# A change to a kernel

A Trainium2 kernel in Tile. Each change is traced through the code before it is run; then its result is given, and at the end why.

## The inputs

From the reference program:

~~~python
D_MODEL = 1024
BATCH = 1
SEQ = 256
DEPTH = 2
GRID_W = 64
CTX_LEN = 256
ATTN_HEADS = 4
ATTN_HEAD_DIM = 64
ATTN_V_DIM = 2 * ATTN_HEAD_DIM
ATTN_WIDTH = ATTN_HEADS * ATTN_V_DIM
QK_WIDTH = ATTN_HEADS * 2 * ATTN_HEAD_DIM
POOL_WINDOWS = (2, 4, 8, 16)
POOL_WIDTH = D_MODEL // 4
POOL_GROUP = POOL_WIDTH // len(POOL_WINDOWS)
CONV_WIDTH = D_MODEL // 4
CONV_KERNEL = 31
CONV_PAD = CONV_KERNEL // 2
MIX_WIDTH = ATTN_WIDTH + POOL_WIDTH + CONV_WIDTH
IN_WIDTH = 2 * QK_WIDTH + ATTN_WIDTH + POOL_WIDTH + 2 * CONV_WIDTH
SPLITS = (QK_WIDTH, 2 * QK_WIDTH, 2 * QK_WIDTH + ATTN_WIDTH,
          2 * QK_WIDTH + ATTN_WIDTH + POOL_WIDTH,
          2 * QK_WIDTH + ATTN_WIDTH + POOL_WIDTH + CONV_WIDTH)
FFN_HIDDEN = ((8 * D_MODEL + 3 * 256 - 1) // (3 * 256)) * 256
ROPE_THETA = 10000.0
EPS = 1e-6
BLOCK_Q = 128
HEAD_DIM = 64
MLA_HEADS = D_MODEL // 2 // HEAD_DIM
MLA_NOPE = 64
MLA_ROPE = 32
MLA_QK = MLA_NOPE + MLA_ROPE
MLA_V = HEAD_DIM
Q_BLOCK = 128
def setup_inputs(seed=0):
    out = dict(first_inputs(seed))
    for name, value in second_inputs(seed + 1).items():
        if name != "x":
            out[name + "_2"] = value
    return out
def setup_inputs(seed=0):
    import zlib
    import numpy as np
    out = dict(_drawn_inputs(seed))
    spreads = {}
    factors = {'norm1_g': 6.968,
     'q_norm_g': 8.0,
     'k_norm_g': 8.0,
     'lambda_q1': 4.4,
     'lambda_k1': 7.047,
     'subln_g': 7.154,
     'pool_scale': 8.0,
     'conv_dw_b': 8.0,
     'conv_ln_g': 8.0,
     'conv_ln_b': 8.0,
     'norm2_g': 5.604,
     'attn_norm_2': 6.51,
     'g_cq_2': 8.0,
     'g_ckv_2': 8.0,
     'g_mla_q_2': 8.0,
     'g_mla_k_2': 8.0,
     'g_dil_q_2': 8.0,
     'g_dil_k_2': 8.0,
     'ffn_norm_2': 2.938,
     'conv_b_2': 6.028,
     'lambda_q2': 8.0}
    for name, (base, spread) in spreads.items():
        noise = np.random.default_rng([zlib.crc32(name.encode()), seed]).standard_normal(out[name].shape)
        drawn = base * np.exp(spread * noise) if base else spread * noise
        out[name] = __import__('jax').numpy.asarray(drawn.astype(out[name].dtype))
    for name, factor in factors.items():
        out[name] = (out[name] * factor).astype(out[name].dtype)
    return out
~~~

## The kernel

This version passes the check below. Parts that the changes do not touch are left out, as marked.

~~~python
import math
from contextlib import ExitStack, nullcontext
import numpy as np
import concourse.bass as bass
import concourse.tile as tile
from concourse import mybir
F32 = mybir.dt.float32
F32R = mybir.dt.float32r
BF16 = mybir.dt.bfloat16
I32 = mybir.dt.int32
AF = mybir.ActivationFunctionType
ALU = mybir.AluOpType
AX = mybir.AxisListType
PSUM = mybir.MemoryType.PSUM if hasattr(mybir, "MemoryType") else bass.MemoryType.PSUM
DRAM = bass.MemoryType.DRAM
P = 128
D = 1024
KD = D // P
SEQ = 256
DEPTH = 2
GRID_W = 64
H1, HD = 4, 64
FF = 2816
NF = FF // P
EPS = 1e-6
CONV_K = 31
CPAD = CONV_K // 2
MH, MQK, MNOPE, MROPE = 8, 96, 64, 32
QL, KVL = 384, 256
DH = 8
THETA = 10000.0
MAGIC = float(0x5F3759DF)
RND = float(1.5 * 2 ** 23)
NEG = -1.0e30
LAG = 2
TAPS = 1.4
C_ID, C_COS, C_SIN, C_INVF, C_SELC, C_SELB, NCONST = 0, 128, 256, 384, 400, 402, 402 + 256
def _bucket(rel):
    nb, n = 16, np.abs(rel)
    max_exact = nb // 2
    large = max_exact + (
        np.log(np.maximum(n, 1).astype(np.float32) / np.float32(max_exact)) / np.float32(math.log(1024 / max_exact))
        * np.float32(nb - max_exact)
    ).astype(np.int32)
    large = np.minimum(large, nb - 1)
    return (rel > 0).astype(np.int32) * nb + np.where(n < max_exact, n, large)
def _constants():
    k = np.zeros((P, NCONST), np.float32)
    k[:, C_ID:C_ID + P] = np.eye(P, dtype=np.float32)
    t = np.arange(SEQ)
    half = HD // 2
    inv = np.float32(THETA) ** (-np.arange(0, half, 2, dtype=np.float32) / np.float32(half))
    ang = np.concatenate(
        [(t // GRID_W).astype(np.float32)[:, None] * inv, (t % GRID_W).astype(np.float32)[:, None] * inv], axis=-1)
    cos, sin = np.cos(ang).astype(np.float32), np.sin(ang).astype(np.float32)
    ci = np.repeat(cos, 2, axis=1)
    si = np.stack([-sin, sin], axis=-1).reshape(SEQ, HD)
    for tt in range(2):
        k[:, C_COS + tt * HD:C_COS + (tt + 1) * HD] = ci[tt * P:(tt + 1) * P]
        k[:, C_SIN + tt * HD:C_SIN + (tt + 1) * HD] = si[tt * P:(tt + 1) * P]
    mh = MROPE // 2
    k[:, C_INVF:C_INVF + mh] = np.float32(THETA) ** (-np.arange(mh, dtype=np.float32) / np.float32(mh))
    for s in range(2):
        for r in (s, s + 2):
            k[r, C_SELC + s] = 1.0
            k[r, C_SELB + s * P:C_SELB + (s + 1) * P] = 1.0
    band = np.zeros((SEQ, 4, SEQ), np.float32)
    for g, w in enumerate((2, 4, 8, 16)):
# ... lines 69 to 77 left out
    one[32] = np.where(cnt > 0, np.log(np.maximum(cnt, 1)), NEG)
    return {"k_main": k, "k_band": band.reshape(2, P, 4 * SEQ), "k_one": one}
class _Space:
    pass
class _Kernel:
    def __init__(self, ctx, tc, io, out):
        self.tc, self.nc, self.io, self.out = tc, tc.nc, io, out
# ... lines 85 to 87 left out
        pool = lambda name, bufs, **kw: ctx.enter_context(tc.tile_pool(name=name, bufs=bufs, **kw))
# ... lines 89 to 104 left out
    def nm(self, s):
        self.n += 1
        return f"{s}{self.n}"
    def A8(self, shape, dt=F32):
        return self.big.tile(shape, dt, tag="A8", name=self.nm("a8_"))
    def S4(self, shape, dt=F32):
        return self.s4.tile(shape, dt, tag="S4", name=self.nm("s4_"))
    def S2(self, shape, dt=F32):
        return self.s2.tile(shape, dt, tag="S2", name=self.nm("s2_"))
    def sm(self, n, dt=F32):
        assert n <= 32
        t = self.small.tile([P, 32], dt, tag="sm", name=self.nm("sm_"))
        return t[:, :n]
    def bank(self, pool="aux"):
        return getattr(self, pool).tile([P, 512], F32, tag=pool, name=self.nm(f"{pool}_"))
    def dma(self, dst, src):
        last = self.last
        with self.tc.issue_after(last) if last is not None else nullcontext():
            i = self.nc.sync.dma_start(dst, src)
        self.last = getattr(i, "ins", i)
    def mm(self, o, lhsT, rhs, start=True, stop=True):
        self.nc.tensor.matmul(o, lhsT, rhs, start=start, stop=stop)
    def rstd(self, ss, n, inv_d):
        g = self.nc.gpsimd
        v, y = self.sm(n), self.sm(n)
        g.tensor_scalar(v, ss, float(inv_d), EPS, op0=ALU.mult, op1=ALU.add)
        g.tensor_tensor(y, v, self.mhalf[:, :n], op=ALU.pow)
        return y
    def rstd8(self, ss, n, inv_d, extra=1.0):
        v_ = self.nc.vector
        v, y, a = self.sm(n), self.sm(n), self.sm(n)
        v_.tensor_scalar(v, ss, float(inv_d), EPS, op0=ALU.mult, op1=ALU.add)
        v_.tensor_scalar(y.bitcast(I32), v.bitcast(I32), -0.5, MAGIC, op0=ALU.mult, op1=ALU.add)
        for it in range(3):
            v_.scalar_tensor_tensor(a, y, -0.5, y, op0=ALU.mult, op1=ALU.mult)
            v_.tensor_mul(a, a, v)
            v_.scalar_tensor_tensor(y, a, 1.5, y, op0=ALU.add, op1=ALU.mult)
        if extra != 1.0:
            v_.tensor_scalar(y, y, float(extra), None, op0=ALU.mult)
        return y
    def pop(self, n=1):
        for _ in range(min(n, len(self.later))):
            self.later.pop(0)()
    def flush(self):
        self.pop(len(self.later))
    def load(self, view, a, b):
        n = a * b
        raw = self.wraw.tile([P, 1024], F32, tag="raw", name=self.nm("raw_"))
        self.dma(raw[:, :n].rearrange("p (a b) -> p a b", a=a), view)
        return raw
    def piece(self, view, a, b):
        nc = self.nc
        n = a * b
        raw = self.load(view, a, b)
        hl = self.whl.tile([P, 2, 1024], F32R, tag="hl", name=self.nm("hl_"))
        nc.scalar.copy(hl[:, 0, :n], raw[:, :n])
        nc.vector.tensor_sub(hl[:, 1, :n], raw[:, :n], hl[:, 0, :n].bitcast(F32))
        hi = hl[:, 0, :n].rearrange("p (a b) -> p a b", a=a)
        lo = hl[:, 1, :n].rearrange("p (a b) -> p a b", a=a)
        return hi, lo
    def wview(self, w, k0, nk, c0, c1):
        return w[k0 * P:(k0 + nk) * P, c0:c1].rearrange("(k p) c -> p k c", p=P)
    def dense(self, stat, nk, w, c0, c1, toks, evac, splits=None, kpp=None, early=False):
        n = c1 - c0
        splits = splits or [(0, n)]
        kpp = kpp or max(1, 1024 // n)
        banks = {(t, j): self.bank("acc") for t in toks for j in range(len(splits))}
        for k0 in range(0, nk, kpp):
            kn = min(kpp, nk - k0)
            hi, lo = self.piece(self.wview(w, k0, kn, c0, c1), kn, n)
            for t in toks:
                for kk in range(kn):
                    k = k0 + kk
                    for j, (s0, s1) in enumerate(splits):
                        o = banks[t, j][:, :s1 - s0]
                        self.mm(o, stat(0, k, t), hi[:, kk, s0:s1], start=(k == 0), stop=False)
                        self.mm(o, stat(0, k, t), lo[:, kk, s0:s1], start=False, stop=False)
                        self.mm(o, stat(1, k, t), hi[:, kk, s0:s1], start=False, stop=(k == nk - 1))
                if early and k0 == 0:
                    self.flush()
                if k0 + kn == nk:
                    for j, (s0, s1) in enumerate(splits):
                        evac(t, j, banks[t, j][:, :s1 - s0])
            if k0 + kn < nk:
                self.pop(-(-len(self.later) * kpp // (nk - k0 - kn)))
            yield
    def transpose4(self, srcs, rows=P):
        b = self.bank()
        for j, s in enumerate(srcs):
            self.nc.tensor.transpose(b[:rows, j * P:(j + 1) * P], s, self.ident)
        return b[:rows, :len(srcs) * P].rearrange("p (j t) -> p j t", t=P)
    def setup(self):
        nc, io = self.nc, self.io
        km = self.cst.tile([P, NCONST], F32, tag="km", name="km")
        nc.scalar.dma_start(km, io["k_main"])
        rows = self.S2([16, P])
        self.dma(rows[0:8, :], io["c"].rearrange("o (k p) -> (o k) p", p=P))
        self.dma(rows[8:16, :], io["c_ctx"].rearrange("(k p) -> k p", p=P))
        self.ident = km[:, C_ID:C_ID + P]
        self.cosI = km[:, C_COS:C_COS + P].rearrange("p (t d) -> p t d", t=2)
        self.sinS = km[:, C_SIN:C_SIN + P].rearrange("p (t d) -> p t d", t=2)
        self.invf = km[:, C_INVF:C_INVF + 16]
        self.selc = km[0:4, C_SELC:C_SELC + 2]
        self.selb = [km[0:4, C_SELB + s * P:C_SELB + (s + 1) * P] for s in range(2)]
        self.mean_w = self.cst.tile([P, P], F32, tag="mean_w", name="mean_w")
        nc.gpsimd.memset(self.mean_w, 1.0 / 256.0)
        self.mean_c = self.mean_w[:, 0:1]
        self.ones = self.cst.tile([P, P], F32, tag="ones", name="ones")
        nc.gpsimd.memset(self.ones, 1.0)
        self.mhalf = self.cst.tile([P, 32], F32, tag="mhalf", name="mhalf")
        nc.gpsimd.memset(self.mhalf, -0.5)
        b = self.bank()
        nc.tensor.transpose(b[:, :16], rows, self.ident[:16, :16])
        cc, th, si = self.sm(16), self.sm(16), self.sm(16)
        nc.vector.tensor_copy(cc, b[:, :16])
        nc.scalar.activation(th, cc, AF.Tanh, scale=0.5)
        nc.vector.tensor_scalar(cc, cc, 0.5, None, op0=ALU.mult)
        nc.vector.scalar_tensor_tensor(si, th, 1.0, cc, op0=ALU.add, op1=ALU.mult)
        self.cs = self.cst.tile([P, KD, 4], F32R, tag="cs", name="cs")
        self.csf = self.cst.tile([P, KD, 2], F32, tag="csf", name="csf")
        v = si.rearrange("p (s k) -> p k s", s=2)
        nc.vector.tensor_copy(self.csf, v)
        nc.vector.tensor_copy(self.cs[:, :, 0:2], v)
        nc.vector.tensor_sub(self.cs[:, :, 2:4], v, self.cs[:, :, 0:2].bitcast(F32))
    def columns(self, items, tag):
        nc = self.nc
        n = max(r + ap.shape[0] for r, ap, _ in items)
        rows = self.setp.tile([n, P], F32, tag=f"rows{tag[:3]}", name=self.nm("rows"))
        if any(ap.shape[1] < P for _, ap, _ in items):
            nc.gpsimd.memset(rows, 0.0)
        for r, ap, c in items:
            self.dma(rows[r:r + ap.shape[0], c:c + ap.shape[1]], ap)
        def turn():
            b = self.bank()
            nc.tensor.transpose(b[:, :n], rows, self.ident[:n, :n])
            cols = self.lay.tile([P, n], F32, tag=tag, name=self.nm(tag))
            nc.vector.tensor_copy(cols, b[:, :n])
            return cols
        return turn
    def ada_bias(self, l, part, dst):
        self.dma(dst, self.io["b_mod"][l:l + 1, part * D:(part + 1) * D].partition_broadcast(P))
    def ada_rows_native(self, l, part):
        banks = [self.bank("acc") for _ in range(2)]
# ... lines 248 to 275 left out
    def ada_sums(self, l, part, streams):
        accs = {s: self.S4([P, D]) for s in streams}
        for k in range(KD):
            raw = self.load(self.wview(self.io["w_mod"][l], k, 1, part * D, (part + 1) * D), 1, D)
            for s in streams:
                c = self.csf[:, k, s:s + 1]
                if k == 0:
                    self.nc.vector.tensor_scalar(accs[s], raw, c, None, op0=ALU.mult)
                else:
                    self.nc.vector.scalar_tensor_tensor(accs[s], raw, c, accs[s], op0=ALU.mult, op1=ALU.add)
            yield
        self._accs = accs
    def rows_to_cols(self, dst, bcol):
        rows, sel = self._rows
        for n in range(2):
            b = self.bank()
            for j in range(4):
                self.mm(b[:, 2 * j:2 * j + 2], rows[n][:, j * P:(j + 1) * P], sel)
            self.nc.vector.tensor_tensor(
                dst[:, 4 * n:4 * n + 4, :], b[:, 0:8].rearrange("p (k s) -> p k s", s=2),
                bcol[:, 4 * n:4 * n + 4].unsqueeze(2).to_broadcast([P, 4, 2]), op=ALU.add)
    def sums_to_cols(self, dst, bcol):
        for s, acc in self._accs.items():
            b = self.bank()
            for j in range(KD):
                self.mm(b[:, j:j + 1], acc[:, j * P:(j + 1) * P], self.ones[:, 0:1])
            self.nc.vector.tensor_add(dst[:, :, s], b[:, 0:KD], bcol)
    def rows_to_gates(self, gates):
        rows, _ = self._rows
        for n in range(2):
            for s, g in enumerate(gates):
                b = self.bank()
                self.mm(b, self.selb[s], rows[n])
                self.nc.vector.tensor_add(g[:, n * 512:(n + 1) * 512], g[:, n * 512:(n + 1) * 512], b)
    def sums_to_gates(self, gates):
        for s, acc in self._accs.items():
            for n in range(2):
                b = self.bank()
                self.mm(b, self.ones, acc[:, n * 512:(n + 1) * 512])
                self.nc.vector.tensor_add(
                    gates[s][:, n * 512:(n + 1) * 512], gates[s][:, n * 512:(n + 1) * 512], b)
    def gate(self, l, part, slot):
        g = self.gatep.tile([P, D], F32, tag=f"gate{slot}", name=self.nm("gate"), bufs=1)
        self.ada_bias(l, part, g)
        return g
    def half_square(self, x, h, ss):
        junk = self.junkp.tile([P, 512], BF16, tag="junk", name=self.nm("jk"))
        self.nc.scalar.activation(
            junk, x[:, h * 512:(h + 1) * 512], AF.Square, scale=D ** -0.5, accum_out=ss[:, h:h + 1])
    def mean_square(self, x):
        ss = self.sm(2)
        for h in range(2):
            self.half_square(x, h, ss)
        return self.halves_rstd(ss)
    def halves_rstd(self, ss, y=None):
        g, v, y = self.nc.gpsimd, self.sm(1), self.sm(1) if y is None else y
        g.tensor_scalar(v, ss[:, 0:1], ss[:, 1:2], EPS, op0=ALU.add, op1=ALU.add)
        g.tensor_tensor(y, v, self.mhalf[:, :1], op=ALU.pow)
        return y
    def parts(self, T):
        if T > 256:
            return [self.A8([P, 4, T], F32R) for _ in range(2)]
        t = self.A8([P, 2, 4, T], F32R)
        return [t[:, 0], t[:, 1]]
    def norm_out(self, T):
        if T <= 256:
            ts = [self.A8([P, 2, 4, T], F32R) for _ in range(2)]
            return [[t[:, 0], t[:, 1]] for t in ts]
        return [[self.A8([P, 4, T], F32R) for _ in range(2)] for _ in range(2)]
    def norm_front(self, x):
        xs, r = self.S4([P, D]), self.mean_square(x)
        for h in range(2):
            cs = slice(h * 512, (h + 1) * 512)
            self.nc.vector.tensor_scalar(xs[:, cs], x[:, cs], r, None, op0=ALU.mult)
        return xs
    def norm_back(self, x, t, G, S, out, halves=(0, 1)):
        nc = self.nc
        i = t * P
        for h in halves:
# ... lines 355 to 362 left out
            else:
# ... lines 364 to 372 left out
                nc.vector.tensor_sub(lo, tmp, hi.bitcast(F32))
    def norm_T(self, res, toks, G, S, out, scaled=True):
        for t in toks:
            self.norm_back(self.norm_front(res(t)) if scaled else res(t), t, G, S, out)
    def norm_step(self, res, G, S, out):
        def done(t):
            xs = self.norm_front(res(t))
            self.later.append(lambda: self.norm_back(xs, t, G, S, out))
        return done
# ... lines 382 to 390 left out
        def products(dst, h, hi, lo, c0, c1):
            for j in range(2):
                o = dst[j][:, c0:c1]
                for kk in range(4):
                    wh, wl = hi[:, kk, j * P:(j + 1) * P], lo[:, kk, j * P:(j + 1) * P]
                    self.mm(o, wh, hT[0][h][:, kk, c0:c1], start=(h == 0 and kk == 0), stop=False)
                    self.mm(o, wh, hT[1][h][:, kk, c0:c1], start=False, stop=False)
                    self.mm(o, wl, hT[0][h][:, kk, c0:c1], start=False, stop=(h == 1 and kk == 3))
# ... lines 399 to 415 left out
    def glu(self, T):
        nc = self.nc
        def act(f, g, u, hi, lo):
            th = self.S2([P, T])
            nc.scalar.activation(th, g, AF.Tanh, scale=0.5)
            nc.vector.scalar_tensor_tensor(th, th, 1.0, g, op0=ALU.add, op1=ALU.mult)
            nc.vector.scalar_tensor_tensor(th, th, 0.5, u, op0=ALU.mult, op1=ALU.mult)
            nc.scalar.copy(hi, th)
            nc.vector.tensor_sub(lo, th, hi.bitcast(F32))
        return act
# ... lines 426 to 506 left out
    def setup1(self, l):
        nc, io = self.nc, self.io
        lam_init = 0.8 - 0.6 * math.exp(-0.3 * l)
        rows = lambda ap: ap.rearrange("(k p) -> k p", p=P)
        it, r, at = [], 0, {}
        for name, ap in (
            ("n1", rows(io["norm1_g"][l])), ("n2", rows(io["norm2_g"][l])), ("ps", rows(io["pool_scale"][l])),
            ("db", rows(io["conv_dw_b"][l])), ("lg", rows(io["conv_ln_g"][l])), ("lb", rows(io["conv_ln_b"][l])),
            ("dw", io["conv_dw_w"][l].rearrange("t (c p) -> (t c) p", p=P)), ("sg", io["subln_g"][l:l + 1, :]),
        ):
            it.append((r, ap, 0))
            at[name] = r
            r += ap.shape[0]
        for name in ("q_norm_g", "k_norm_g"):
            at[name] = r
            it.append((r, io[name][l:l + 1, :], 0))
            it.append((r, io[name][l:l + 1, :], HD))
            r += 1
        tcols = self.columns(it, f"c1_{l}")
        tbcol = self.columns([(0, rows(io["b_mod"][l]), 0)], f"cb_{l}")
        lay = lambda shape, tag: self.lay.tile(
            shape, F32, tag=tag if len(shape) == 4 and shape[1] == 2 or tag == "poolw" else f"{tag}{l}", name=f"{tag}{l}")
        gb = self.setp.tile([P, 6, HD], F32, tag="gb", name=self.nm("gb"))
        pw = lay([P, 2, P], "poolw")
        nc.gpsimd.memset(pw, 0.0)
        for j, name in enumerate(("q_norm_g", "k_norm_g", "lambda_q1", "lambda_q2", "lambda_k1", "lambda_k2")):
            self.dma(gb[:, j, :], io[name][l:l + 1, :].partition_broadcast(P))
        for g in range(4):
            o = (g % 2) * HD
            self.dma(pw[o:o + HD, g // 2, o:o + HD], io["pool_w"][l, g])
        S = _Space()
        def rest():
            cols, bcol = tcols(), tbcol()
            sg = lay([P, 1], "sg")
            nc.vector.tensor_scalar(sg, cols[:, at["sg"]:at["sg"] + 1], 1.0 - lam_init, None, op0=ALU.mult)
            ropeA, ropeB = lay([P, 2, 2, HD], "ropeA"), lay([P, 2, 2, HD], "ropeB")
            for j in range(2):
                for tt in range(2):
                    nc.vector.tensor_mul(ropeA[:, j, tt, :], self.cosI[:, tt, :], gb[:, j, :])
                    sv = self.sinS[:, tt, :].rearrange("p (i e) -> p i e", e=2)
                    gv = gb[:, j, :].rearrange("p (i e) -> p i e", e=2)
                    ov = ropeB[:, j, tt, :].rearrange("p (i e) -> p i e", e=2)
                    for e in range(2):
                        nc.vector.tensor_mul(ov[:, :, e], sv[:, :, e], gv[:, :, 1 - e])
            nc.vector.tensor_mul(gb[:, 2:4, :], gb[:, 2:4, :], gb[:, 4:6, :])
            lsum, lexp = self.sm(2), self.sm(2)
            nc.vector.tensor_reduce(lsum, gb[:, 2:4, :], AX.X, ALU.add)
            nc.scalar.activation(lexp, lsum, AF.Exp)
            nlam = lay([P, 1], "nlam")
            nc.vector.tensor_sub(nlam, lexp[:, 1:2], lexp[:, 0:1])
            nc.vector.tensor_scalar(nlam, nlam, -lam_init, None, op0=ALU.add)
            S.cols, S.bcol, S.sg, S.ropeA, S.ropeB, S.nlam = cols, bcol, sg, ropeA, ropeB, nlam
            S.col = lambda name, j=0: cols[:, at[name] + j:at[name] + j + 1]
            S.part = lambda p: bcol[:, p * KD:(p + 1) * KD]
        S.at, S.pw, S.rest = at, pw, rest
        S.mod = lay([P, 4, KD, 2], "mod")
        return S
    def modulation(self, S, l, which, gname):
        lay = lambda tag: self.lay.tile([P, 2, KD], F32, tag=f"{tag}{l}{which}", name=f"{tag}{l}{which}")
        G, Sv = lay("G"), lay("S")
        for s in range(2):
            self.nc.vector.scalar_tensor_tensor(
                G[:, s, :], S.mod[:, 2 * which + 1, :, s], 1.0, S.cols[:, S.at[gname]:S.at[gname] + KD],
                op0=ALU.add, op1=ALU.mult)
            self.nc.vector.tensor_copy(Sv[:, s, :], S.mod[:, 2 * which, :, s])
        return (lambda t: G[:, t // 2, :]), (lambda t: Sv[:, t // 2, :])
    def start(self):
        nc, io = self.nc, self.io
        rows = lambda ap: ap.rearrange("(k p) -> k p", p=P)
        cols = self.columns([(0, rows(io["norm1_g"][0]), 0), (KD, rows(io["b_mod"][0, 0:2 * D]), 0)], "c0_0")()
        nc.vector.tensor_scalar(cols[:, 2 * KD:], cols[:, 2 * KD:], 1.0, None, op0=ALU.add)
        res = [self.A8([P, 2, D]) for _ in range(2)]
        for t in range(4):
            nc.scalar.dma_start(res[t // 2][:, t % 2, :], io[("x", "ctx")[t // 2]][0, t % 2 * P:(t % 2 + 1) * P, :])
        xT = [self.A8([P, 4, 512]) for _ in range(2)]
        hT = self.norm_out(512)
        G = self.lay.tile([P, 2, KD], F32, tag="G00", name="G00")
        Sv = self.lay.tile([P, 2, KD], F32, tag="S00", name="S00")
        ps = self.bank("ob")
        banks = [[self.bank("acc") for _ in range(2)] for _ in range(2)]
        wm = io["w_mod"][0]
        def mod(c):
            rb, r = self.bank(), self.S2([4, 512])
            for half in range(2):
                hi, lo = self.piece(self.wview(wm, 4 * half, 4, D + c * 256, D + (c + 1) * 256), 4, 256)
                for kk in range(4):
                    k = 4 * half + kk
                    self.mm(rb[0:4, 0:256], self.cs[:, k, 0:4], hi[:, kk, :], start=(k == 0), stop=False)
                    self.mm(rb[0:2, 0:256], self.cs[:, k, 0:2], lo[:, kk, :], start=False, stop=(k == KD - 1))
            nc.scalar.copy(r[0:4, 0:256], rb[0:4, 0:256])
            for half in range(2):
                raw = self.load(self.wview(wm, 4 * half, 4, c * 256, (c + 1) * 256), 4, 256)
                raw = raw.rearrange("p (a b) -> p a b", a=4)
                for kk in range(4):
                    k = 4 * half + kk
                    self.mm(rb[0:2, 256:512], self.csf[:, k, :], raw[:, kk, :], start=(k == 0), stop=(k == KD - 1))
            nc.scalar.copy(r[0:2, 256:512], rb[0:2, 256:512])
            for j in range(2):
                k = 2 * c + j
                o = ps[:, 4 * k:4 * k + 4]
                self.mm(o[:, 0:2], r[0:4, j * P:(j + 1) * P], self.selc)
                nc.tensor.transpose(o[:, 2:4], r[0:2, 256 + j * P:256 + (j + 1) * P], self.ident[:2, :2])
                nc.vector.scalar_tensor_tensor(
                    G[:, :, k], o[:, 0:2], cols[:, 2 * KD + k:2 * KD + k + 1],
                    cols[:, k:k + 1].to_broadcast([P, 2]), op0=ALU.add, op1=ALU.mult)
                nc.vector.tensor_scalar(Sv[:, :, k], o[:, 2:4], cols[:, KD + k:KD + k + 1], None, op0=ALU.add)
        def turn():
            for t in range(4):
                x = res[t // 2][:, t % 2, :]
                nc.vector.tensor_scalar(x, x, self.mean_square(x), None, op0=ALU.mult)
                for h in range(2):
                    b = self.transpose4([x[:, (4 * h + j) * P:(4 * h + j + 1) * P] for j in range(4)])
                    dst = xT[h][:, :, t * P:(t + 1) * P]
                    if h == 0:
                        nc.vector.tensor_copy(dst, b)
                    else:
                        nc.scalar.copy(dst, b)
        def products(c):
            hi, lo = self.piece(self.wview(io["w_in"][0], 2 * c, 2, 1792, 2304), 2, 512)
            for j in range(2):
                k = 2 * c + j
                h, kk = k // 4, k % 4
                for s in range(2):
                    v = xT[h][:, kk, s * SEQ:(s + 1) * SEQ]
                    nc.vector.tensor_scalar(v, v, G[:, s, k:k + 1], Sv[:, s, k:k + 1], op0=ALU.mult, op1=ALU.add)
                nc.scalar.copy(hT[0][h][:, kk, :], xT[h][:, kk, :])
                nc.vector.tensor_sub(hT[1][h][:, kk, :], xT[h][:, kk, :], hT[0][h][:, kk, :].bitcast(F32))
                for ab in range(2):
                    for ct in range(2):
                        o, w = banks[ab][ct], slice(ab * 256 + ct * P, ab * 256 + (ct + 1) * P)
                        self.mm(o, hi[:, j, w], hT[0][h][:, kk, :], start=(k == 0), stop=False)
                        self.mm(o, hi[:, j, w], hT[1][h][:, kk, :], start=False, stop=False)
                        self.mm(o, lo[:, j, w], hT[0][h][:, kk, :], start=False, stop=(k == KD - 1))
        mod(0)
        turn()
        mod(1)
        products(0)
        S = self.setup1(0)
        mod(2)
        products(1)
        mod(3)
        products(2)
        products(3)
        S.rest()
        self.conv_room(2)
        for ct in range(2):
            self.conv_gate(ct, banks[0][ct], banks[1][ct], 512, 2)
        return S, hT
    def qk_chunk(self, S, which, stat, w_in, toks, dstT, rq, gname):
        nc = self.nc
        nt = len(toks)
        s = self.A8([P, nt, 512]) if nt > 2 else self.S4([P, nt, 512])
        ssq = self.sm(32)
        def evac(t, j, b):
            nc.scalar.copy(s[:, t, :], b)
            sq = self.S2([P, 512])
            nc.scalar.activation(sq, b, AF.Square)
            nc.vector.tensor_reduce(ssq[:, t * 8:(t + 1) * 8], sq.rearrange("p (g d) -> p g d", d=HD), AX.X, ALU.add)
        def rope(t):
            sv = s[:, t, :].rearrange("p (g d) -> p g d", d=HD)
            tmp = self.S2([P, 8, HD])
            s4 = sv.rearrange("p g (i e) -> p g i e", e=2)
            t4 = tmp.rearrange("p g (i e) -> p g i e", e=2)
            B4 = S.ropeB[:, which, t, :].rearrange("p (i e) -> p i e", e=2)
            for e in range(2):
                nc.vector.tensor_mul(
                    t4[:, :, :, e], s4[:, :, :, 1 - e], B4[:, :, e].unsqueeze(1).to_broadcast([P, 8, 32]))
            nc.vector.tensor_mul(sv, sv, S.ropeA[:, which, t, :].unsqueeze(1).to_broadcast([P, 8, HD]))
            nc.vector.tensor_add(sv, sv, tmp)
        def finish(t):
            if t < 2:
                rope(t)
            if which == 1:
                sv = s[:, t, :].rearrange("p (g d) -> p g d", d=HD)
                nc.vector.tensor_mul(
                    sv, sv, self.rk[:, t * 8:(t + 1) * 8].unsqueeze(2).to_broadcast([P, 8, HD]))
        def turn(t):
            b2 = self.transpose4([s[:, t, j * P:(j + 1) * P] for j in range(4)])
            d = dstT[:, :, t * P:(t + 1) * P]
            if t < 2:
                nc.scalar.copy(d, b2)
            else:
                nc.scalar.activation(d, b2, AF.Identity, scale=S.col(gname))
# ... lines 690 to 703 left out
        def mms(o, t, k, hi, lo, start, stop):
            self.mm(o, mstat(0, k, t), hi, start=start, stop=False)
            self.mm(o, mstat(0, k, t), lo, start=False, stop=False)
            self.mm(o, mstat(1, k, t), hi, start=False, stop=stop)
# ... lines 708 to 748 left out
    def layer1(self, l, S, xin, hT):
        nc, io = self.nc, self.io
# ... lines 751 to 753 left out
        TQ = len(q_toks) * P
# ... lines 755 to 765 left out
        for kt in range(2):
            self.dma(band[:, kt], io["k_band"][kt].rearrange("p (g t) -> p g t", g=4))
        qT = self.A8([P, H1, TQ])
        kT = self.A8([P, H1, 512])
        rq = self.lay.tile([P, 4, 8], F32, tag=f"rq{l}", name=f"rq{l}")
        def main():
            yield from self.qk_chunk(S, 0, stat, w_in, q_toks, qT, rq, "q_norm_g")
            yield from self.qk_chunk(S, 1, stat, w_in, kv_toks, kT, rq, "k_norm_g")
            yield from self.pool_mix(S, stat, w_in, q_toks, band, mB)
            v.append(self.A8([P, 4, 512]))
            yield from self.dense(
                stat, KD, w_in, 1024, 1536, kv_toks, lambda t, j, b: nc.scalar.copy(v[0][:, t, :], b))
# ... lines 778 to 782 left out
        mstat = lambda hl, k, t: (mA if k < 4 else mB)[hl][:, k % 4, t * P:(t + 1) * P]
        res = {}
        def add(gts):
            def evac(t, n, b):
                cs = slice(n * 512, (n + 1) * 512)
                tmp = self.S2([P, 512])
                nc.vector.tensor_mul(tmp, b, gts[t // 2][:, cs])
                r = res[t // 2][:, t % 2, cs]
                nc.vector.tensor_add(r, r, tmp)
            return evac
        hT2 = None
        if not last:
            gates = [self.gate(l, 2, s) for s in streams]
            def side():
                yield from self.ada_rows_parts(l, 2)
                self.rows_to_gates(gates)
                for p, d in ((3, 2), (4, 3)):
                    yield from self.ada_rows_parts(l, p)
                    self.rows_to_cols(S.mod[:, d], S.part(p))
            rf = lambda t: res[t // 2][:, t % 2, :]
            out = self.out_proj(mstat, io["w_out"][l], TQ, add(gates), lambda t: done(t))
            def side_all():
                yield from side()
                for _ in range(2):
                    next(out)
                    yield
            self.weave(self.diff_attention(S, qT, kT, v, rq, q_toks, mA, LAG), side_all(), 26 / 17)
            for s, name in enumerate(("x", "ctx")):
                res[s] = self.reload(name)
            G2, S2 = self.modulation(S, l, 1, "n2")
            hT2 = self.norm_out(512)
# ... lines 814 to 835 left out
            def done_ffn(t):
                if t == 0:
                    end["hT"] = self.norm_out(512)
                    end["step"] = self.norm_step(rf, *self.modulation(nxt[0], l + 1, 0, "n1"), end["hT"])
                end["step"](t)
            self.weave(
                self.ffn_wide(hT2, io["w_ffn_in"][l], io["w_ffn_out"][l], self.glu(512), add(g2), done_ffn),
                side2(), 0.85)
            return nxt[0], res[0], end["hT"]
        res[0] = xin
        nc.gpsimd.memset(S.mod[:, 2:4, :, 1], 0.0)
        G2, S2 = self.modulation(S, l, 1, "n2")
# ... lines 848 to 856 left out
        def side3():
            yield from self.ada_sums(l, 5, [0])
            self.sums_to_gates(g2)
            bias.extend(self.dil_bias())
            nxt.append(self.prepare2(0))
            yield
            yield
            nxt[0].rest()
# ... lines 865 to 869 left out
    def reload(self, name):
        r = self.A8([P, 2, D])
        for tt in range(2):
            self.dma(r[:, tt, :], self.io[name][0, tt * P:(tt + 1) * P, :])
        return r
    def weave(self, main, side, rate):
        due = 0.0
        for _ in main:
            due += rate
            while due >= 1.0:
                due -= 1.0
                next(side, None)
        for _ in side:
            pass
# ... lines 884 to 888 left out
            def average(gp):
                pb = self.bank()
                for g in range(2):
                    for kt in range(2):
                        self.mm(pb[:, g * 256:(g + 1) * 256], u[:, kt, gp * P:(gp + 1) * P],
                                band[:, kt, 2 * gp + g, :], start=(kt == 0), stop=(kt == 1))
                nc.scalar.copy(pT[0:64, gp, :], pb[0:64, 0:256])
                nc.scalar.copy(pT[64:128, gp, :], pb[64:128, 256:512])
            def mix(gp):
                yb = self.bank()
                self.mm(yb[:, 0:256], S.pw[:, gp, :], pT[:, gp, :])
                hi, lo = (mB[q][:, gp, s * 256:(s + 1) * 256] for q in range(2))
                nc.scalar.activation(hi, yb[:, 0:256], AF.Identity, scale=S.col("ps", gp))
                nc.vector.scalar_tensor_tensor(
                    lo, yb[:, 0:256], S.col("ps", gp), hi.bitcast(F32), op0=ALU.mult, op1=ALU.subtract)
# ... lines 904 to 924 left out
    def conv_room(self, ns):
        nc = self.nc
        self.up = up = self.conv.tile([P, 2, ns, SEQ + 2 * CPAD], F32, tag="up", name=self.nm("up"))
        nc.gpsimd.memset(up[:, :, :, 0:CPAD], 0.0)
        nc.gpsimd.memset(up[:, :, :, CPAD + SEQ:], 0.0)
    def conv_gate(self, ct, a, b, T, ns):
        th = self.S2([P, T])
        self.nc.scalar.activation(th, b[:, :T], AF.Tanh, scale=0.5)
        self.nc.vector.scalar_tensor_tensor(
            self.up[:, ct, :, CPAD:CPAD + SEQ], th.rearrange("p (s t) -> p s t", s=ns), 1.0,
            a[:, :T].rearrange("p (s t) -> p s t", s=ns), op0=ALU.add, op1=ALU.mult)
# ... lines 936 to 997 left out
    def diff_attention(self, S, qT, kT, v, rq, toks, mA, lag):
# ... lines 999 to 1001 left out
        def front(h, t):
# ... lines 1003 to 1009 left out
            for c in range(2):
                sb = self.bank()
                rows = slice(c * HD, (c + 1) * HD)
                self.mm(sb[:, :nk * P], qT[rows, h, t * P:(t + 1) * P], kT[rows, h, k0:k0 + nk * P])
                r = rq[:, t, 2 * h + c:2 * h + c + 1]
                nc.vector.tensor_reduce(mx[:, c:c + 1], sb[:, :nk * P], AX.X, ALU.max)
# ... lines 1016 to 1022 left out
        def back(h, t, p):
            kt = keys(t)
            if h == 0:
                obank[t] = self.bank("ob")
            tb = self.transpose4([p[:, 0, j * P:(j + 1) * P] for j in range(len(kt))])
            aT = self.S2([P, len(kt), P])
            nc.scalar.copy(aT, tb)
            for j in range(len(kt)):
                self.mm(obank[t][:, h * P:(h + 1) * P], aT[:, j, :], v[:, kt[j], h * P:(h + 1) * P],
                        start=(j == 0), stop=(j == len(kt) - 1))
            if h == H1 - 1:
                norm(t)
# ... lines 1035 to 1044 left out
            def turn():
                tb = self.transpose4([on[:, i, :] for i in range(H1)])
                hi, lo = (mA[q][:, :, t * P:(t + 1) * P] for q in range(2))
                nc.scalar.activation(hi, tb, AF.Identity, scale=S.sg)
                nc.vector.scalar_tensor_tensor(lo, tb, S.sg, hi.bitcast(F32), op0=ALU.mult, op1=ALU.subtract)
# ... lines 1050 to 1062 left out
    def setup2(self):
        nc, io = self.nc, self.io
        pr = self.small.tile([2, P], I32, tag="posr", name="posr", bufs=1)
        self.dma(pr, io["positions_2"].rearrange("o (t p) -> (o t) p", p=P))
        rb = self.small.tile([33, 8], F32, tag="relb", name="relb", bufs=1)
        self.dma(rb[0:32, :], io["rel_bias_2"])
        two = self.S4([33, 2, 511])
        oh, bv = two[:, 0, :], two[0:8, 1, :]
        self.dma(oh, io["k_one"])
        yield
        yield
        prf = self.small.tile([2, P], F32, tag="posf", name="posf", bufs=1)
# ... lines 1075 to 1094 left out
        nc.vector.tensor_scalar(ang, ang, lim, -lim, op0=ALU.min, op1=ALU.max)
        half = self.sm(1)
        nc.vector.memset(half, math.pi / 2)
        self.mcos = self.lay.tile([P, 2, 16], F32, tag="mcos", name="mcos")
        self.msin = self.lay.tile([P, 2, 16], F32, tag="msin", name="msin")
        a3 = ang.rearrange("p (t i) -> p t i", t=2)
        nc.scalar.activation(self.msin, a3, AF.Sin)
        nc.vector.scalar_tensor_tensor(ang, ang, -1.0, ang, op0=ALU.mult, op1=ALU.max)
        nc.scalar.activation(self.mcos, a3, AF.Sin, scale=-1.0, bias=half)
        nc.vector.memset(rb[32:33, :], 1.0)
        b = self.bank()
# ... lines 1106 to 1109 left out
        dr = self.dram.tile([8, P, 511], F32, tag="dbias", name="dbias")
        nc.scalar.dma_start(dr, bv.unsqueeze(1).to_broadcast([8, P, 511]))
        self.dr = dr
    def dil_bias(self):
        out = []
        a = self.dr[:, :, :]
        for qt in range(2):
            t = self.A8([P, DH, SEQ])
            src = bass.AP(tensor=a.tensor, offset=a.offset + 255 - qt * P, ap=[[510, P], [P * 511, DH], [1, SEQ]])
            self.dma(t, src)
            out.append(t)
        return out
    def prepare2(self, l):
        nc, io = self.nc, self.io
        rows = lambda ap: ap.rearrange("(k p) -> k p", p=P)
        at, it, r = {}, [], 0
        for name, ap in (
            ("an", rows(io["attn_norm_2"][l])), ("fn", rows(io["ffn_norm_2"][l])), ("cq", rows(io["g_cq_2"][l])),
            ("ckv", rows(io["g_ckv_2"][l])), ("cb", rows(io["conv_b_2"][l])), ("w0", rows(io["conv_w_2"][l, 0])),
            ("mq", io["g_mla_q_2"][l:l + 1, 0:MNOPE]), ("mk", io["g_mla_k_2"][l:l + 1, 0:MNOPE]),
        ):
# ... lines 1131 to 1133 left out
        for name in ("g_dil_q_2", "g_dil_k_2"):
            at[name] = r
            it += [(r, io[name][l:l + 1, :], 0), (r, io[name][l:l + 1, :], HD)]
            r += 1
        ta = self.columns(it, f"c2a_{l}")
        tb = self.columns([(0, rows(io["conv_w_2"][l, 1]), 0), (44, rows(io["conv_w_2"][l, 2]), 0)], f"c2b_{l}")
        gb = self.setp.tile([P, 2, MROPE], F32, tag="gb2", name=self.nm("gb"))
        for j, name in enumerate(("g_mla_q_2", "g_mla_k_2")):
            self.dma(gb[:, j, :], io[name][l:l + 1, MNOPE:MQK].partition_broadcast(P))
        S = _Space()
        def rest():
            ca, cb = ta(), tb()
            lay = lambda shape, tag: self.lay.tile(shape, F32, tag=f"{tag}{l}", name=f"{tag}{l}")
            S.cols = lambda name, n: ca[:, at[name]:at[name] + n]
            S.col = lambda name, j=0: ca[:, at[name] + j:at[name] + j + 1]
            S.wc = lambda t, f: (
# ... lines 1150 to 1166 left out
    def norm2(self, xres, space, end):
        ss = {}
        def done(t, n):
            if not end:
                end["hT"], end["rs"] = self.norm_out(SEQ), {}
            gain = space().cols("an", KD)
            x = xres[:, t, :]
            if n == 0:
                ss[t] = self.sm(2)
            self.half_square(x, n, ss[t])
            if n == 1:
                name = self.nm("rs")
                end["rs"][t] = self.halves_rstd(ss[t], self.lay.tile([P, 1], F32, tag=name, name=name))
            self.later.append(lambda: self.norm_back(x, t, lambda t: gain, None, end["hT"], (n,)))
        return done
    def layer2(self, l, S, xres, bias, begin):
        nc, io = self.nc, self.io
# ... lines 1184 to 1187 left out
        lay = lambda shape, tag: self.lay.tile(shape, F32, tag=f"{tag}{l}", name=f"{tag}{l}")
        def rope(x, which, t, heads):
            tmp = self.S2([P, heads, MROPE])
            for e in range(2):
                sl, so = slice(e * 16, (e + 1) * 16), slice((1 - e) * 16, (2 - e) * 16)
                nc.vector.tensor_mul(
                    tmp[:, :, sl], x[:, :, so], rB[:, which, t, sl].unsqueeze(1).to_broadcast([P, heads, 16]))
            nc.vector.tensor_mul(x, x, rA[:, which, t, :].unsqueeze(1).to_broadcast([P, heads, MROPE]))
            nc.vector.tensor_add(x, x, tmp)
        res = lambda t: xres[:, t, :]
        stat = lambda hl, k, t: hT[hl][k // 4][:, k % 4, t * P:(t + 1) * P]
        w_in = io["w_in_2"][l]
# ... lines 1200 to 1203 left out
        def square(b, t, n, out):
            jk = self.junkp.tile([P, 512], BF16, tag="junk", name=self.nm("jk"))
            nc.scalar.activation(jk[:, :n], b, AF.Square, scale=rs[t], accum_out=out)
        latT = [self.A8([P, 5, SEQ], F32R) for _ in range(2)]
        def turn_latent(t, q, j0, j1, g):
            for j in range(j0, j1):
                v = lat[t][:, j * P:(j + 1) * P]
                nc.vector.tensor_scalar(v, v, rl[t][q], None, op0=ALU.mult)
            b = self.transpose4([lat[t][:, j * P:(j + 1) * P] for j in range(j0, j1)])
            for j in range(j0, j1):
                hi, lo = (latT[x][:, j, t * P:(t + 1) * P] for x in range(2))
                gc = col(g, j - j0)
                nc.scalar.activation(hi, b[:, j - j0, :], AF.Identity, scale=gc)
                nc.vector.scalar_tensor_tensor(
                    lo, b[:, j - j0, :], gc, hi.bitcast(F32), op0=ALU.mult, op1=ALU.subtract)
        rl = {t: {} for t in toks}
        def ev_cq(t, j, b):
            nc.scalar.activation(lat[t][:, 0:QL], b, AF.Identity, scale=rs[t])
            square(b, t, QL, ms[t][:, 0:1])
            rl[t][0] = self.rstd(ms[t][:, 0:1], 1, 1.0 / QL)
            self.later.append(lambda: turn_latent(t, 0, 0, 3, "cq"))
        def ev_ckv(t, j, b):
            nc.scalar.activation(lat[t][:, QL:], b, AF.Identity, scale=rs[t])
            square(b[:, 0:KVL], t, KVL, ms[t][:, 1:2])
            square(b[:, KVL:], t, MROPE, skr[t])
            rl[t][1] = self.rstd(ms[t][:, 1:2], 1, 1.0 / KVL)
            self.later.append(lambda: turn_latent(t, 1, 3, 5, "ckv"))
            rope(lat[t][:, QL + KVL:].unsqueeze(1), 1, t, 1)
# ... lines 1232 to 1247 left out
                def turn():
                    b2 = self.transpose4([s[:, j * P:(j + 1) * P] for j in range(4)])
                    d = dstT[:, :, t * P:(t + 1) * P]
                    if which == 0:
                        nc.scalar.copy(d, b2)
                    else:
                        nc.scalar.activation(d, b2, AF.Identity, scale=dgain)
# ... lines 1255 to 1262 left out
        def ev_q(t, j, b):
# ... lines 1264 to 1275 left out
            def turn(g):
                b2 = self.transpose4([qs[t][:, 4 * g + i, :] for i in range(4)], rows=MQK)
                nc.scalar.copy(qT[0:MQK, 4 * g:4 * g + 4, t * P:(t + 1) * P], b2)
            for g in range(2):
                self.later.append(lambda g=g: turn(g))
        def ev_kv(t, j, b):
# ... lines 1282 to 1302 left out
            def turn(g):
                b2 = self.transpose4([ks[t][:, 4 * g + i, :] for i in range(4)], rows=MQK)
                nc.scalar.activation(
                    kT[0:MQK, 4 * g:4 * g + 4, t * P:(t + 1) * P], b2, AF.Identity, scale=kgain[0:MQK])
            for g in range(2):
                self.later.append(lambda g=g: turn(g))
        def drain(g):
            for _ in g:
                pass
        drain(self.dense(stat, KD, w_in, 0, QL, toks, ev_cq, kpp=2))
        drain(self.dense(stat, KD, w_in, QL, base, toks, ev_ckv, kpp=2))
# ... lines 1314 to 1369 left out
                def turn():
                    tb = self.transpose4([on[:, j * P:(j + 1) * P] for j in range(4)])
                    hi, lo = (mix[q][:, 4 * vi:4 * vi + 4, t * P:(t + 1) * P] for q in range(2))
                    nc.scalar.copy(hi, tb)
                    nc.vector.tensor_sub(lo, tb, hi.bitcast(F32))
                    turned.append(t)
# ... lines 1376 to 1388 left out
        def main():
            yield from attention(
                lambda h, t: qT[0:MQK, h, t * P:(t + 1) * P], lambda h: kT[0:MQK, h, :], mrq, None, 0)
            yield from attention(
                lambda h, t: dqT[sl(h), h // 2, t * P:(t + 1) * P], lambda h: dkT[sl(h), h // 2, :], drq,
                lambda h, t: bias[t][:, h, :], 1)
        def ev_add(t, n, b):
            cs = slice(n * 512, (n + 1) * 512)
            nc.vector.tensor_add(res(t)[:, cs], res(t)[:, cs], b)
        out = self.out_proj(lambda hl, k, t: mix[hl][:, k, t * P:(t + 1) * P],
                            io["w_out_2"][l], SEQ, ev_add, lambda t: done(t), first=0)
        def side():
            yield from dil_chunk(1, base + 512, dkT)
            self.flush()
            yield from self.dense(
                stat, KD, w_in, base + 1024, base + 1536, toks,
                lambda t, j, b: nc.scalar.activation(vv[:, 1, t, :], b, AF.Identity, scale=rs[t]))
            while len(turned) < 2:
                yield
            for _ in range(4):
                next(out)
                yield
                yield
        self.weave(main(), side(), 1.2)
        hT2 = self.norm_out(SEQ)
        done = self.norm_step(res, lambda t: S.cols("fn", KD), None, hT2)
        drain(out)
        self.flush()
        nxt, end = [], {}
        def side2():
            if not last:
                yield
                yield
                nxt.append(self.prepare2(l + 1))
                yield
                yield
                nxt[0].rest()
# ... lines 1426 to 1429 left out
    def run(self):
        self.setup()
        S, hT = self.start()
        S, x, hT = self.layer1(0, S, None, hT)
        self.store = lambda t, n: self.nc.sync.dma_start(
            self.out[0, t * P:(t + 1) * P, n * 512:(n + 1) * 512], x[:, t, n * 512:(n + 1) * 512])
        S, bias, begin = self.layer1(1, S, x, hT)
        for l in range(DEPTH):
            S, begin = self.layer2(l, S, x, bias, begin)
_INS = [
    "x", "c", "ctx", "c_ctx", "w_mod", "b_mod", "norm1_g", "w_in", "q_norm_g", "k_norm_g", "lambda_q1", "lambda_k1",
    "lambda_q2", "lambda_k2", "subln_g", "pool_w", "pool_scale", "conv_dw_w", "conv_dw_b", "conv_ln_g", "conv_ln_b",
    "w_out", "norm2_g", "w_ffn_in", "w_ffn_out", "positions_2", "rel_bias_2", "attn_norm_2", "w_in_2", "g_cq_2",
# ... lines 1443 to 1445 left out
def kernel(**inputs):
# ... lines 1447 to 1449 left out
    arrays, io = {}, {}
# ... lines 1451 to 1454 left out
    for full, a in arrays.items():
        io[full[3:-5]] = nc.dram_tensor(full, a.shape, mybir.dt.from_np(a.dtype), kind="ExternalInput").ap()
    out = nc.dram_tensor("out_0_dram", (1, SEQ, D), F32, kind="ExternalOutput").ap()
    with tile.TileContext(nc) as tc:
        with ExitStack() as ctx:
            _Kernel(ctx, tc, io, out).run()
    r = run_bass_kernel_spmd(nc, [arrays], core_ids=[0])
    return r.results[0]["out_0_dram"]
~~~

## The check

Each version is built for the chip and then run in the instruction-level simulator with its race detector on. The run must end, and the outputs must be finite and agree with the reference within bounds. A version can fail by a data race, a semaphore race, a deadlock, NaN or inf, wrong values, a read of memory that it has not written, or a refusal by the build. The simulator fills memory that was never written with NaN and refuses most reads of bytes that still belong to an earlier tile. Tile gives a tile its slot at its first write; tiles of one tag take their slots in the order in which the code first writes them, while other ready work may be reordered; a deadlock over slots is found when the kernel is built. The race detector takes semaphore waits and drains, with what follows from them, as order. Queue order serves between TensorE's matmuls and transposes, except in the row-tile case below; on another engine it does not order a compute instruction's write after an earlier compute instruction's read, whatever the distance. It also counts as data races, when nothing orders them, two engines on one PSUM bank and 32-partition quadrant, reads included; two matmuls from different row tiles of one tiling mode into one bank and quadrant; and two Pool instructions in which different Q7 cores both read or both write the same 16 partitions, the cores being counted from each operand's start partition. A wait on an engine's compute instruction covers its earlier compute instructions. Most reads of SBUF or PSUM bytes last written under another tensor's name are refused, padding included.

## Change 1, to the kernel above

~~~diff
--- before.py
+++ after.py
@@ -34,7 +34,7 @@
 NEG = -1.0e30
 LAG = 2
 TAPS = 1.4
-C_ID, C_COS, C_SIN, C_INVF, C_SELC, C_SELB, NCONST = 0, 128, 256, 384, 400, 402, 402 + 256
+C_ID, C_SELC, C_COS, C_SIN, C_INVF, C_SELB, NCONST = 0, 128, 130, 258, 386, 402, 402 + 256
 def _bucket(rel):
     nb, n = 16, np.abs(rel)
     max_exact = nb // 2
@@ -196,10 +196,11 @@
     def setup(self):
         nc, io = self.nc, self.io
         km = self.cst.tile([P, NCONST], F32, tag="km", name="km")
-        nc.scalar.dma_start(km, io["k_main"])
+        nc.scalar.dma_start(km[:, :C_COS], io["k_main"][:, :C_COS])
         rows = self.S2([16, P])
         self.dma(rows[0:8, :], io["c"].rearrange("o (k p) -> (o k) p", p=P))
         self.dma(rows[8:16, :], io["c_ctx"].rearrange("(k p) -> k p", p=P))
+        self.late = lambda: nc.scalar.dma_start(km[:, C_COS:], io["k_main"][:, C_COS:])
         self.ident = km[:, C_ID:C_ID + P]
         self.cosI = km[:, C_COS:C_COS + P].rearrange("p (t d) -> p t d", t=2)
         self.sinS = km[:, C_SIN:C_SIN + P].rearrange("p (t d) -> p t d", t=2)
@@ -573,11 +574,9 @@
     def start(self):
         nc, io = self.nc, self.io
         rows = lambda ap: ap.rearrange("(k p) -> k p", p=P)
-        cols = self.columns([(0, rows(io["norm1_g"][0]), 0), (KD, rows(io["b_mod"][0, 0:2 * D]), 0)], "c0_0")()
-        nc.vector.tensor_scalar(cols[:, 2 * KD:], cols[:, 2 * KD:], 1.0, None, op0=ALU.add)
         res = [self.A8([P, 2, D]) for _ in range(2)]
-        for t in range(4):
-            nc.scalar.dma_start(res[t // 2][:, t % 2, :], io[("x", "ctx")[t // 2]][0, t % 2 * P:(t % 2 + 1) * P, :])
+        def xload(t):
+            self.dma(res[t // 2][:, t % 2, :], io[("x", "ctx")[t // 2]][0, t % 2 * P:(t % 2 + 1) * P, :])
         xT = [self.A8([P, 4, 512]) for _ in range(2)]
         hT = self.norm_out(512)
         G = self.lay.tile([P, 2, KD], F32, tag="G00", name="G00")
@@ -586,6 +585,7 @@
         banks = [[self.bank("acc") for _ in range(2)] for _ in range(2)]
         wm = io["w_mod"][0]
         def mod(c):
+            nonlocal cols
             rb, r = self.bank(), self.S2([4, 512])
             for half in range(2):
                 hi, lo = self.piece(self.wview(wm, 4 * half, 4, D + c * 256, D + (c + 1) * 256), 4, 256)
@@ -594,13 +594,22 @@
                     self.mm(rb[0:4, 0:256], self.cs[:, k, 0:4], hi[:, kk, :], start=(k == 0), stop=False)
                     self.mm(rb[0:2, 0:256], self.cs[:, k, 0:2], lo[:, kk, :], start=False, stop=(k == KD - 1))
             nc.scalar.copy(r[0:4, 0:256], rb[0:4, 0:256])
+            if c == 0:
+                xload(0)
+                turns = self.columns([(0, rows(io["norm1_g"][0]), 0), (KD, rows(io["b_mod"][0, 0:2 * D]), 0)], "c0_0")
             for half in range(2):
                 raw = self.load(self.wview(wm, 4 * half, 4, c * 256, (c + 1) * 256), 4, 256)
+                if c == 0:
+                    xload(1 + half)
                 raw = raw.rearrange("p (a b) -> p a b", a=4)
                 for kk in range(4):
                     k = 4 * half + kk
                     self.mm(rb[0:2, 256:512], self.csf[:, k, :], raw[:, kk, :], start=(k == 0), stop=(k == KD - 1))
             nc.scalar.copy(r[0:2, 256:512], rb[0:2, 256:512])
+            if c == 0:
+                xload(3)
+                cols = turns()
+                nc.vector.tensor_scalar(cols[:, 2 * KD:], cols[:, 2 * KD:], 1.0, None, op0=ALU.add)
             for j in range(2):
                 k = 2 * c + j
                 o = ps[:, 4 * k:4 * k + 4]
@@ -637,8 +646,10 @@
                         self.mm(o, hi[:, j, w], hT[0][h][:, kk, :], start=(k == 0), stop=False)
                         self.mm(o, hi[:, j, w], hT[1][h][:, kk, :], start=False, stop=False)
                         self.mm(o, lo[:, j, w], hT[0][h][:, kk, :], start=False, stop=(k == KD - 1))
+        cols = None
         mod(0)
         turn()
+        self.late()
         mod(1)
         products(0)
         S = self.setup1(0)
~~~

### Trace

1. The hunks, in order.
 - Constants: the column offsets of `k_main`/`km` move. `C_ID` stays 0, `C_SELC` 384→400 becomes 128, `C_COS` 130, `C_SIN` 258, `C_INVF` 386, `C_SELB` 402, `NCONST` 658.
 - `setup`: the one load of `km` becomes a load of columns 0:130 on the scalar queue. `self.late` stores a lambda that loads 130:658.
 - `start`: the `columns` call and the +1 on its last 8 columns leave the head. The four scalar-queue loads of `res` become `xload(t)` on `self.dma` (sync).
 - `mod`: `nonlocal cols`. For c == 0 it adds `xload(0)`, `columns(...)`, `xload(1)`, `xload(2)`, `xload(3)`, `turns()` and the +1.
 - End of `start`: `cols = None` before `mod(0)`, and `self.late()` after `turn()`.

2. Do the new offsets overlap? ID is 0:128 and SELC 128:130 (two columns). COS is 130:258 (2·64), SIN 258:386, INVF 386:402 (16), and SELB 402:658 (2·128). They are contiguous with no overlap. The tuple has seven names and seven values. The old layout had SELC at 400:402 and INVF at 384:400, so the widths agree. `_constants` writes through the names: `k[:, C_INVF:C_INVF + mh]` with mh 16 and `k[r, C_SELC + s]` with s 0 or 1. Lines 69 to 77 are left out; they build `band` and `one`, and the printed writes to `k` are all by name.

3. Are the two DMA slices legal? The first is [128,130] fp32 from a [128,658] row, 520 bytes per partition. The second is [128,528], 2112 bytes. Source and destination shapes match. Partitions come from dim 0. Start byte 520 is a multiple of 4. The alignment rule is met.

4. Who reads `km` before `late` is issued? The lambda runs after `mod(0)` and `turn()`. In between, `setup` transposes `rows` with `self.ident[:16, :16]`, columns 0:16, in the first load. `self.cosI`, `sinS`, `invf` and `selb` are only views, made with no access. `mod(0)` uses `self.selc`, `km[0:4, 128:130]`, in the first load. It also uses `self.ident[:2, :2]`. `turns()` uses `self.ident[:24, :24]`. `turn()` uses `transpose4` with `self.ident`, 0:128. All lie below column 130.

5. Who reads the late part? `cosI` and `sinS` are read in `rest()` of `setup1`, called as `S.rest()` after `products(3)`. `selb` is read in `rows_to_gates`, in layer1. `invf` is used in `setup2`'s left-out lines, later still. All are traced after `self.late()`, so each is a read after write that Tile makes wait. Does `mod` read them earlier? It names only `selc` and `ident`. Closed.

6. Is `km` one tile with two writes a slot problem? `km` takes its slot at its first write. The second write touches disjoint columns of the same live tile. `cst` tiles are persistent and `self.cosI` keeps using them. A release depends on all accessors, and the last comes later.

7. The closure over `cols`. `mod` declares `nonlocal cols`; does an enclosing function bind it? `cols = None` is in `start`, so the compiler finds the binding although it stands after the `def`. `products` does not use `cols`. In `mod(0)` the first use of `cols` is the +1, right after `cols = turns()` and ahead of the loop over j. `mod(1..3)` use the value kept from c = 0. `turns` is local to `mod(0)`, used only there.

8. Contents of `cols`. n = max(0+8, 8+16) = 24, so the tile is [128,24]: 0:8 norm gains, 8:16 shift bias, 16:24 scale bias with +1. The reader takes `cols[:, 2*KD+k]` for k = 0, 1 and the gains at k. The +1 is traced before the loop. Correct values.

9. PSUM slots: does `turns()` inside `mod(0)` deadlock the "aux" pool? In `mod(0)`, `rb` is an aux bank held from its first matmul until the copy `nc.scalar.copy(r[0:2, 256:512], rb[0:2, 256:512])`. `turns()` takes its own aux bank after that copy is traced, and `rb` has no later reader: the loop over j reads `r` and `ps`, not `rb`. Even with one aux buffer the new bank waits for that copy, which waits for nothing newer. Before the change the bank came before `rb`. No cycle.

10. The `rb` groups: the first group is columns 0:256 and the second 256:512. The second's `start=True` clears the bits of the bank on quadrant 0, but the first group is closed and copied out. The copy at `r[0:4, 0:256]` reads data, which the clear leaves. The order is unchanged from before.

11. `raw` slots. `self.dma` chains every sync DMA that it issues behind `self.last`, with `issue_after`. If an `xload` or a `columns` DMA sits behind a load waiting for a slot, is there a cycle? Sync order in `mod(0)`: w-piece 0, w-piece 1, x0, norm1_g, b_mod, raw half 0, x1, raw half 1, x2, x3. Then `turn()` has no sync DMA. A raw load waits on earlier raw tiles' readers. The pieces' raw tiles are read by `scalar.copy` and `tensor_sub`, and their `hl` slots by matmuls on `self.cs`. `self.cs` needs the c rows, which stand earlier on sync, and `ident`, on the scalar queue. Raw half 0's readers are matmuls on `csf` and `rb`. None needs x or `cols`. x loads write `res` A8 tiles.

12. A8 slot order. First writes: before, `res[0]`, `res[1]`, then `xT`, `hT`. Now x0 writes `res[0]` first in `mod(0)`, x2 writes `res[1]` later, still before `turn()` writes `xT[0]` and `xT[1]`, and `products` writes `hT`. The sequence is the same: res0, res1, xT0, xT1, hT. No A8 was written earlier in `setup`. The number live together is unchanged.

13. `rows` of `columns`: the `setp` tile with tag `rowsc0_` is first written at r 0:8 (norm1_g) and 8:24 (b_mod). All widths are P, so no memset is needed: `io["b_mod"][0, 0:2*D]` gives [16,128]. The transpose reads rows 0:24, all written. Tag `rows{tag[:3]}` is "rowsc0_", not shared with `c1_`. The `lay` tag `c0_0` is likewise single. Its first write now comes after `G00`? `G` is first written in the j loop, after `cols`. Different tags in any case.

14. The S2 pool: in `mod(0)`, `r` is first written at its scalar copy; `columns` adds no S2. Both `rows` and `r` remain in order. The `sm` tag: `columns` uses none.

15. Is x fully loaded before `turn()`? x0, x1, x2, x3: `xload(0)`, then `xload(1 + half)` with half 0 and 1, then `xload(3)`. Indices: t//2 gives 0,0,1,1 and t%2 gives 0,1,0,1, matching the old loop. `turn()` reads each with `mean_square(x)` afterwards. Tile gives the wait, whichever queue issued it.

16. `raw` handling: `raw` in the second loop is the whole [128,1024] tile, n = 1024, all written by its load. `xload` between load and rearrange touches nothing of it. `self.dma` inside `mod` updates `self.last`, plain sequencing only. Sync carries no compute, and `issue_after` adds an edge to an earlier instruction, so edges run forwards. The late load on the scalar queue needs no slot and waits for no reader of columns 130:658. Its semaphore is Tile's own.

17. PSUM "ob" bank `ps`: `o[:, 0:2]` and the transpose at `o[:, 2:4]` are untouched. The Trainium skill's PSUM page says a `first_mm` clears bits, not data, so neighbours keep values. The readers are traced between, as before.

18. Weighing. The riskiest new access is the deferred write of `km[:, 130:658]`. It is closed by `self.late()` standing before `S.rest()`, and by `selc` having moved below column 130, where the first load covers it. The second risk, the closure, is closed by `cols = turns()` ahead of the j loop. Pool sizes are in left-out lines, but no added tile raises the number live. The forecast is a pass.

Verdict before the run: it passes the check (chance of passing: 95 in 100).

### Result

The version passed the check.

## Why change 1 passed

A near version read memory that it had not written, or went out of bounds:

~~~text
RuntimeError: Attempt to read data for sbuf tensor km_102 (id: 6) accessed memory that's uninitialized
~~~

From that version to this one:

~~~diff
--- before.py
+++ after.py
@@ -35,5 +35,5 @@
 LAG = 2
 TAPS = 1.4
-C_ID, C_COS, C_SIN, C_INVF, C_SELC, C_SELB, NCONST = 0, 128, 256, 384, 400, 402, 402 + 256
+C_ID, C_SELC, C_COS, C_SIN, C_INVF, C_SELB, NCONST = 0, 128, 130, 258, 386, 402, 402 + 256
 def _bucket(rel):
     nb, n = 16, np.abs(rel)
@@ -197,9 +197,9 @@
         nc, io = self.nc, self.io
         km = self.cst.tile([P, NCONST], F32, tag="km", name="km")
-        nc.scalar.dma_start(km[:, C_ID:C_ID + P], io["k_main"][:, C_ID:C_ID + P])
+        nc.scalar.dma_start(km[:, :C_COS], io["k_main"][:, :C_COS])
         rows = self.S2([16, P])
         self.dma(rows[0:8, :], io["c"].rearrange("o (k p) -> (o k) p", p=P))
         self.dma(rows[8:16, :], io["c_ctx"].rearrange("(k p) -> k p", p=P))
-        self.late = lambda: nc.scalar.dma_start(km[:, C_ID + P:], io["k_main"][:, C_ID + P:])
+        self.late = lambda: nc.scalar.dma_start(km[:, C_COS:], io["k_main"][:, C_COS:])
         self.ident = km[:, C_ID:C_ID + P]
         self.cosI = km[:, C_COS:C_COS + P].rearrange("p (t d) -> p t d", t=2)
~~~

The place most easily broken is the first read of `km` before `self.late()` is called. `mod(0)` runs ahead of it and executes `self.mm(o[:, 0:2], r[0:4, j * P:(j + 1) * P], self.selc)`, where `selc` is `km[0:4, C_SELC:C_SELC + 2]`. With `C_SELC` at 128 and `C_COS` at 130, the load `km[:, :C_COS]` covers columns 0:130, so both selector columns are written; `ident` at 0:128 is covered too. `cosI` and `sinS` are read only in `S.rest()`, after `self.late()`, and `selb` and `invf` later still.

The near version loaded only `km[:, C_ID:C_ID + P]`, columns 0:128, while `C_SELC` stood at 400. Its message names `km_102` and uninitialized memory. It does not name the reader; likely it is the `selc` matmul in `mod(0)`, the only printed read outside 0:128 traced before the late load. Tile orders a read after writes traced before it, and here the write was traced after. The uninitialized-read rule comes from the stated check and the message; the trace order comes from the code.

On a chip. No chip run of this version is shown, and a pass in the simulator leaves that open.

The trace in hindsight. The forecast was right. Step 4 decided it, listing every `km` read before `self.late()` as below column 130; step 5 closed the later reads. Step 1 is false in "`C_SELC` 384→400 becomes 128": the old value of `C_SELC` is 400, 384 being `C_INVF`; step 2 gives the old layout rightly. The pass settles the slot and bank doubts of steps 9, 11 and 12.

To carry over. When one load of a constants tile is split and part of it deferred, list every column range read before the deferred load is traced and check that the first load covers it, here `selc` as well as `ident`.
